# A change to a kernel

A Trainium2 kernel in raw Bass. Each change is traced through the code before it is run; then its result is given, and at the end why.

## The inputs

From the reference program:

~~~python
D_MODEL = 1024
BATCH = 1
SEQ = 256
DEPTH = 1
GRID_W = 64
CTX_LEN = 256
M_HEADS = 8
M_QK_DIM = 64
M_V_DIM = 128
M_QK = M_HEADS * M_QK_DIM
M_V = M_HEADS * M_V_DIM
M_CHUNK = 64
H_HEADS = 8
H_K_DIM = 128
H_V_DIM = 128
H_K = H_HEADS * H_K_DIM
H_V = H_HEADS * H_V_DIM
H_CHUNK = 16
FFN_HIDDEN = 2816
N_MOD = 9
EPS = 1e-6
PROJ_SIZES = (M_QK, M_QK, M_V, M_V, 2 * M_HEADS, 2 * M_HEADS,
              H_K, 2 * H_K, H_V, H_V, D_MODEL, D_MODEL)
DEPTH_2 = 2
D_FF = 2816
NSA_HEADS = 8
NSA_GROUPS = 2
NSA_HPG = NSA_HEADS // NSA_GROUPS
NSA_DH = 64
CMP_BLOCK = 32
CMP_STRIDE = 16
CMP_HIDDEN = 256
SEL_BLOCK = 64
SEL_TOPN = 16
WINDOW = 512
Q_BLOCK = 64
GLA_HEADS = 4
GLA_DK = 128
GLA_DV = 256
GLA_RANK = 16
GLA_TAU = 16.0
GLA_CHUNK = 64
REL_BUCKETS = 32
REL_MAX_DIST = 1024
NEG = -1e30
D_IN = sum(W_IN_SPLITS)
_drawn_inputs = setup_inputs
def setup_inputs(seed=0):
    out = dict(first_inputs(seed))
    for name, value in second_inputs(seed + 1).items():
        if name != "x":
            out[name + "_2"] = value
    return out
def setup_inputs(seed=0):
    import zlib
    import numpy as np
    out = dict(_drawn_inputs(seed))
    spreads = {}
    factors = {'mlstm_norm': 4.247,
     'hgrn_lb_logits': 5.844,
     'hgrn_norm': 2.743,
     'cmp_pos_k_2': 4.309,
     'gla_a_b_2': 2.905,
     'ffn2_norm': 3.015}
    for name, (base, spread) in spreads.items():
        noise = np.random.default_rng([zlib.crc32(name.encode()), seed]).standard_normal(out[name].shape)
        drawn = base * np.exp(spread * noise) if base else spread * noise
        out[name] = jnp.asarray(drawn.astype(out[name].dtype))
    for name, factor in factors.items():
        out[name] = (out[name] * factor).astype(out[name].dtype)
    return out
~~~

## The kernel

This version passes the check below. Parts that the changes do not touch are left out, as marked.

~~~python
import math
import numpy as np
import concourse.bass as bass
from concourse import mybir
from contextlib import ExitStack
F32 = mybir.dt.float32
F32R = mybir.dt.float32r
I32 = mybir.dt.int32
ALU = mybir.AluOpType
ACT = mybir.ActivationFunctionType
AX = mybir.AxisListType
P = 128
D = 1024
KD = D // P
S = 256
ST = S // P
F = 2816
FT = F // P
N = 512
CW = 4
# ... lines 21 to 27 stand in the diff
        def sb(name, shape, dt=F32):
            return ctx.enter_context(nc.sbuf_tensor(name, shape, dt))
        def sem(name):
            return ctx.enter_context(nc.semaphore(name))
        ring = sb("ring", [P, SLOTS, CW, N])
        xT = sb("xT", [P, KD, 2 * S])
        ARENA = 26 * 1024
# ... lines 35 to 37 left out
        def parts(name, at, *shape):
            return nc.alloc_sbuf_tensor_at(name, [P, *shape], F32R, offset=at)
        ring_r = parts("ring_parts", FIRST, SLOTS, CW, N)
        xT_r = parts("xT_parts", AT_XT, KD, 2 * S)
        X = sb("X", [P, 2 * ST, D])
# ... lines 43 to 51 stand in the diff
        ss = sb("ss", [P, 2, 4])
        var = sb("var", [P, 4])
        sd = sb("sd", [P, 4])
        spare = sb("spare", [P, 1])
# ... lines 56 to 62 stand in the diff
            v = arena[0:parts, at:at + size]
            if len(shape) == 2:
                return v.rearrange("p (a b) -> p a b", b=shape[1])
            if len(shape) == 3:
# ... lines 67 to 73 stand in the diff
        xTl_r = parts("xT_low_parts", AT_ARENA + 4 * 13312, KD, 2 * S)
        high = parts("ring_high", AT_ARENA + 4 * 17408, SLOTS, CW * N)
        AT_XN = AT_ARENA + 4 * ARENA + 4 * 2 * ST * D
# ... lines 77 to 82 left out
        both = room(4096, 2, 2, S)
        sil2 = room(5120, 2, S)
        def x_low(nt, k, t_, parts=False):
# ... lines 86 to 88 left out
        H = 8
        wg = room(ARENA - KD * P, KD, P)
# ... lines 91 to 107 left out
        lf = room(15376, 4, 2 * S)
# ... lines 109 to 120 left out
        bF = sb("bF", [P, 33])
# ... lines 122 to 125 left out
        lbl = sb("lbl", [P, 2, 2, H])
# ... lines 127 to 131 left out
        gains2 = sb("gains2", [P, 6, KD])
# ... lines 133 to 162 left out
        pair = [ctx.enter_context(nc.psum_tensor(f"pair{i}", [P, 2, N], F32)) for i in range(4)]
        bank = [pair[i // 2][:, i % 2, :] for i in range(8)]
        acc, trb, misc = bank[0:4], bank[4:6], bank[6:8]
        loaded = [sem(f"chunk_loaded{i}") for i in range(SLOTS)]
        read = [sem(f"chunk_read{i}") for i in range(SLOTS)]
# ... lines 168 to 183 left out
        consts = sem("consts_loaded")
        more_consts = sem("more_consts_loaded")
        acc_full = sem("acc_full")
        evac = [sem(f"evacuated{i}") for i in range(4)]
# ... lines 188 to 193 stand in the diff
        resid = sem("residual_updated")
        squares = sem("squares_of_half_summed")
        var_done = sem("first_half_squares_kept")
# ... lines 197 to 255 left out
        NCH = t["stream"].shape[0]
        block = ctx.enter_context(nc.Block())
        class Count:
            def __init__(self):
                self.block = 0
# ... lines 261 to 271 stand in the diff
            order = []
            for f in range(FT):
                order.append(("up", f))
# ... lines 275 to 279 left out
        def up(v, i, per):
            return v if i is None else v + i * per
        @block.sync
# ... lines 283 to 290 stand in the diff
            for n in range(turns * SLOTS, NCH):
                sp.wait_ge(read[n % SLOTS], n // SLOTS)
                sp.dma_start(ring[:, n % SLOTS], t["stream"][n]).then_inc(loaded[n % SLOTS], 16)
        @block.tensor
        def _(pe):
            c = Count()
            owed = []
            def mm(o, l, r, start, stop, inc=None):
                m = pe.matmul(o, l, r, start=start, stop=stop)
                if inc is not None:
                    m.then_inc(inc, 1)
                elif owed:
                    m.then_inc(owed.pop(), 1)
            def chunk_wait(n, i=None, per=0):
                pe.wait_ge(loaded[n % SLOTS], up(16 * (n // SLOTS + 1), i, 16 * per))
            def bank_wait(n, i=None, per=0):
                if n >= 4:
                    pe.wait_ge(evac[n % 4], up(n // 4, i, per))
# ... lines 309 to 314 left out
            def group_tile(n, ch, first, last, lhs, width, rows=P, i=None, cper=0, nper=0):
                bank_wait(n, i, nper)
                for k in range(KD):
                    if first and k % CW == 0:
                        chunk_wait(ch + k // CW, i, cper)
                    inc = None
                    if k == KD - 1:
                        inc = acc_full
                    elif last and k == CW - 1:
                        inc = read[ch % SLOTS]
                    mm(acc[n % 4][0:rows, 0:width], lhs(k), ring[:, (ch + k // CW) % SLOTS, k % CW, 0:width],
# ... lines 326 to 373 stand in the diff
                        if h == 0:
                            pe.wait_ge(rstd_done, c.rstd + t_ + 1)
                        for j in range(4):
# ... lines 377 to 379 left out
                            if owed and j == 0:
                                m.then_inc(owed.pop(), 1)
# ... lines 382 to 388 left out
            def ffn(nt):
                block_chunk.append(c.chunk)
                T = nt * P
                settled()
                def weights(j, i, width):
                    slot = (c.chunk + j) % SLOTS
                    at = slice(i * width, (i + 1) * width)
                    return ring_r[:, slot].rearrange("p a b -> p (a b)")[:, at], high[:, slot, at]
                def up_tile(j, f):
# ... lines 398 to 400 left out
                    for q in range(4):
                        part, half = divmod(q, 2) if f == 0 else divmod(q, 2)[::-1]
                        if f == 0 and half == 0:
                            pe.wait_ge(x_split, c.split - (0 if part else nt))
                        o = pair[f % 2][:, half, :]
                        for k in range(4 * part, 4 * part + 4):
                            wl, wh = weights(j, 2 * k + half, P)
                            last = half == 1 and k == KD - 1
                            inc = (up4_full if nt == 4 else up_full) if last else None
# ... lines 410 to 421 left out
                def down_tile(j, i):
# ... lines 423 to 428 left out
                    for f, t_, n in passes:
                        gh, gl = (gh4[:, f % 2, :], gl4[:, f % 2, :]) if nt == 4 else (gh2[:, f % 4, :], gl2[:, f % 4, :])
                        if nt == 4 and f == 0 and n == 1 and t_ == 0:
                            pe.wait_ge(prod4_done, c.f + FT)
                        wl, wh = weights(j, 2 * (f % 2) + n, N)
                        ts_ = slice(t_ * P, (t_ + 1) * P)
                        inc = None
                        if f == FT - 1:
                            inc = dn_full
                        elif n == 1 and t_ == nt - 1:
                            inc = g4_read if nt == 4 else g_read
                        mm3(down_bank(nt, t_, n), gh[:, ts_], gl[:, ts_], wl, wh, f == 0, f == FT - 1, inc)
# ... lines 441 to 446 stand in the diff
                c.block += 1
            def down(nt, kt, src):
                for n in range(2):
                    for k in range(kt):
                        q = n * kt + k
                        ch = c.chunk + q // CW
                        if q % CW == 0:
                            chunk_wait(ch)
                        for t_ in range(nt):
                            if k == 0:
                                bank_wait(c.acc + t_)
                            inc = None
                            if k == kt - 1:
                                inc = acc_full
                            elif q % CW == CW - 1 and t_ == nt - 1:
                                inc = read[ch % SLOTS]
                            mm(acc[(c.acc + t_) % 4][:, :], src[:, k, t_ * P:(t_ + 1) * P],
                               ring[:, ch % SLOTS, q % CW, :], k == 0, k == kt - 1, inc)
                            if k == kt - 1 and q % CW == CW - 1 and t_ == nt - 1:
                                owed.append(read[ch % SLOTS])
# ... lines 467 to 473 stand in the diff
                    for n, t_ in enumerate(tiles):
                        group_tile(c.acc, c.chunk, n == 0, n == len(tiles) - 1,
                                   lambda k: src[:, k, t_ * P:(t_ + 1) * P], width)
# ... lines 477 to 484 left out
            def dense_features(lo, hi, jobs=(0, 1, 2, 3), rows=P):
                for m, j in enumerate(jobs):
                    bank_wait(c.acc)
                    last = m == len(jobs) - 1
                    for k in range(KD):
                        if m == 0 and k % CW == 0:
                            chunk_wait(c.chunk + k // CW)
                        inc = acc_full if k == KD - 1 else read[c.chunk % SLOTS] if last and k == CW - 1 else None
# ... lines 493 to 496 left out
                owed.append(read[(c.chunk + 1) % SLOTS])
                c.chunk += 2
# ... lines 499 to 505 stand in the diff
                        m.then_inc(tr_full, 1)
                        c.tr += 1
                pe.wait_ge(tr_out, c.tr)
# ... lines 509 to 682 left out
                def turn(h):
                    pe.wait_ge(ns_w, c.ns + h + 1)
                    if c.ns + h:
                        pe.wait_ge(ns_pa, c.ns + h)
                        pe.wait_ge(ns_pb, c.ns + h)
                    L = Lb[:, h % 2, :]
                    for kind in range(2):
                        for u in range(3):
                            o = kind * 384 + u * P
                            pe.transpose(trb[kind][:, u * P:(u + 1) * P], L[:, o:o + P], ident[:, :])
                    for tt in range(2):
                        m = pe.transpose(trb[tt][0:15, 384:N], L[:, 768 + 16 * tt:783 + 16 * tt], ident[:, :])
                    m.then_inc(ns_t, 1)
# ... lines 696 to 720 left out
            def layer():
# ... lines 722 to 753 left out
                pe.wait_ge(attn_done, c.at)
# ... lines 755 to 789 left out
        def _(act):
            c = Count()
            def step(ins):
                c.seq += 1
                ins.then_inc(act_seq, 1)
# ... lines 795 to 824 stand in the diff
                        act.wait_ge(resid, c.resid - 2 * nt + q + 1)
                    elif source == "products":
                        m = c.acc - 4 + q
                        act.wait_ge(evac[m % 4], m // 4 + 1)
# ... lines 829 to 833 left out
                    if n:
                        c.sd += 1
                        act.wait_ge(var_done, c.sd)
                        act.wait_ge(squares, c.squares)
                        act.activation(sd[:, t_:t_ + 1], ss[:, 1, t_:t_ + 1], ACT.Sqrt,
# ... lines 839 to 844 stand in the diff
                    act.wait_ge(x_turned, c.turned)
                    a, b = a_of(t_), b_of(t_)
# ... lines 847 to 852 left out
            def split(b, j):
                ch = block_chunk[b] + j
                act.wait_ge(loaded[ch % SLOTS], 16 * (ch // SLOTS + 1))
                act.activation(high[:, ch % SLOTS, :],
                               ring[:, ch % SLOTS].rearrange("p a b -> p (a b)"), ACT.Copy).then_inc(high_ready, 1)
            def ffn(nt, then_ffn=False):
                def hidden_high(f):
# ... lines 860 to 862 left out
                    act.activation(gh4[:, f % 2, :], gT[:, f, :], ACT.Copy).then_inc(gh4_done, 1)
                def gate_wide(f):
# ... lines 865 to 867 left out
                    act.activation(sil4[:, f % 2, :], pair[f % 2][:, 0, :], ACT.Silu).then_inc(sil4_done, 1)
                def cross_copy(f):
                    act.wait_ge(up_full, c.f + f + 1)
                    if f >= 2:
                        act.wait_ge(both_done, c.f + f - 1)
                    act.activation(cross[:, f % 2, :, :], pair[f % 2][:, :, S:2 * S], ACT.Copy).then_inc(cross_done, 1)
                def gate(f):
                    act.wait_ge(both_done, c.f + f + 1)
                    if f >= 2:
                        act.wait_ge(g_done, c.f + f - 1)
                    act.activation(sil2[:, f % 2, :], both[:, f % 2, 0, :], ACT.Silu).then_inc(sil_done, 1)
                def ahead(j):
                    if j + 3 < BLOCK:
                        split(c.block, j + 3)
                    elif then_ffn and j + 3 < BLOCK + 2:
                        split(c.block + 1, j + 3 - BLOCK)
                split(c.block, 2)
                for j, (what, i) in enumerate(ffn_order(nt)):
# ... lines 886 to 891 stand in the diff
                            sqrt_table()
                    elif nt == 4:
                        if 2 * i + 2 < FT:
                            hidden_high(2 * i + 2)
# ... lines 896 to 909 stand in the diff
                if nt == 2:
                    c.f += FT
                c.block += 1
                c.resid += 2 * nt
            def mlstm():
# ... lines 915 to 918 left out
                for j in range(4):
                    act.wait_ge(acc_full, c.acc + 1)
                    act.activation(km[:, j, :], acc[c.acc % 4][:, :], ACT.Identity,
                                   bias=bF[:, 4 + j:5 + j]).then_inc(evac[c.acc % 4], 1)
# ... lines 923 to 928 left out
                act.activation(lfr[:, 0:S], lfr[:, 0:S], ACT.Exp, scale=-1.0).then_inc(em_done, 1)
# ... lines 930 to 948 left out
            def lower_bounds():
                act.wait_ge(lb_step, 1)
                act.activation(lbl[:, :, :, :], lbl[:, :, :, :], ACT.Exp).then_inc(lb_step, 1)
# ... lines 952 to 1064 left out
            def layer(l):
# ... lines 1066 to 1076 left out
                for x in range(2):
                    act.wait_ge(acc_full, c.acc + 1)
                    act.activation(hid[:, x, :, 0:30],
                                   acc[c.acc % 4][:, 0:64].rearrange("p (a b) -> p a b", b=32)[:, :, 0:30],
                                   ACT.Silu).then_inc(evac[c.acc % 4], 1)
# ... lines 1082 to 1084 left out
                for g in range(2):
                    for t_ in range(2):
                        act.wait_ge(acc_full, c.acc + 1)
                        act.activation(gm2[:, t_, g * N:(g + 1) * N], acc[c.acc % 4][:, :],
                                       ACT.Sigmoid).then_inc(evac[c.acc % 4], 1)
# ... lines 1090 to 1093 left out
                for j in range(4):
                    act.wait_ge(acc_full, c.acc + 1)
                    act.activation(kh[:, j, 0:S], acc[c.acc % 4][:, 0:S], ACT.Copy).then_inc(evac[c.acc % 4], 1)
# ... lines 1097 to 1101 left out
                def take(dst, n, func=ACT.Copy):
                    act.wait_ge(acc_full, c.acc + 1)
                    g, t_ = divmod(n, 2)
                    act.activation(dst[:, t_, g * N:(g + 1) * N], acc[c.acc % 4][:, :],
                                   func).then_inc(evac[c.acc % 4], 1)
# ... lines 1107 to 1118 left out
                split(c.block, 0)
                split(c.block, 1)
                norm(2, "products", lambda t_: gains2[:, 3 * l + 2, :], lambda t_: None, 2)
# ... lines 1122 to 1132 stand in the diff
            hgrn()
            norm(2, "residual", lambda t_: normA[:, 4, :], lambda t_: modT[:, 32:40, 0], 2)
            ffn(2, True)
# ... lines 1136 to 1141 left out
        def _(dve):
            c = Count()
            def step(ins):
# ... lines 1145 to 1186 stand in the diff
                    dve.tensor_scalar(var[:, t_:t_ + 1], ss[:, 0, t_:t_ + 1], EPS, None,
                                      ALU.add).then_inc(var_done, 1)
                c.squares += 2 * nt
                for t_ in range(nt):
                    c.sd += 1
# ... lines 1192 to 1201 stand in the diff
                    dve.wait_ge(x_whole, c.turned + q + 1)
                    high_, whole = xT_r[:, ks, t_ * P:(t_ + 1) * P], x_low(split, ks, t_)
                    step(dve.tensor_copy(high_, whole))
                    dve.tensor_tensor(out=x_low(split, ks, t_, True), in0=whole, in1=high_,
                                      op=ALU.subtract).then_inc(x_split, 1)
                c.turned += 2 * nt
            def low(b, j):
                slot = (block_chunk[b] + j) % SLOTS
                dve.wait_ge(high_ready, b * BLOCK + j + 1)
                w = ring[:, slot].rearrange("p a b -> p (a b)")
                dve.tensor_tensor(out=ring_r[:, slot].rearrange("p a b -> p (a b)"), in0=w, in1=high[:, slot, :],
                                  op=ALU.subtract).then_inc(low_ready, 1)
            def ffn(nt, update, then_ffn=False):
# ... lines 1215 to 1218 left out
                def ahead(j):
                    if j + 3 < BLOCK:
                        low(c.block, j + 3)
                    elif then_ffn and j + 3 < BLOCK + 2:
                        low(c.block + 1, j + 3 - BLOCK)
# ... lines 1224 to 1231 left out
                def both_sum(f):
                    dve.wait_ge(cross_done, c.f + f + 1)
                    dve.tensor_tensor(out=both[:, f % 2, :, :], in0=pair[f % 2][:, :, 0:S], in1=cross[:, f % 2, :, :],
                                      op=ALU.add).then_inc(both_done, 1)
                def product(f):
                    dve.wait_ge(sil_done, c.f + f + 1)
                    fstep(dve.tensor_tensor(out=gf[:, f % 2, :], in0=sil2[:, f % 2, :], in1=both[:, f % 2, 1, :],
                                            op=ALU.mult))
                    if f >= 4:
                        dve.wait_ge(g_read, c.dn + f - 3)
                    fstep(dve.tensor_copy(gh2[:, f % 4, :], gf[:, f % 2, :]))
                    dve.tensor_tensor(out=gl2[:, f % 4, :], in0=gf[:, f % 2, :], in1=gh2[:, f % 4, :],
                                      op=ALU.subtract).then_inc(g_done, 1)
                low(c.block, 2)
                for j, (what, i) in enumerate(ffn_order(nt)):
# ... lines 1247 to 1252 stand in the diff
                    elif nt == 4:
                        if 2 * i + 2 < FT:
                            hidden_low(2 * i + 2)
# ... lines 1256 to 1265 stand in the diff
                        ahead(j)
                    else:
                        ahead(j)
# ... lines 1269 to 1277 left out
            def gated(slot_of):
                def update(t_, n, src, out_of):
# ... lines 1280 to 1285 left out
                    else:
                        ins.then_inc(evac[out_of % 4], 1)
                        dve.wait_ge(evac[out_of % 4], out_of // 4 + 1)
# ... lines 1289 to 1291 left out
            def evacuate(dst, fn):
                dve.wait_ge(acc_full, c.acc + 1)
                fn(dst, acc[c.acc % 4]).then_inc(evac[c.acc % 4], 1)
                c.acc += 1
            def mlstm():
# ... lines 1297 to 1308 left out
                dve.wait_ge(acc_full, c.acc + 1)
                b = acc[c.acc % 4]
                dve.tensor_scalar(igr, b[0:40, :], bF[0:40, 32:33], None, ALU.add)
                dve.tensor_scalar(zr, b[64:104, :], bF[64:104, 32:33], None,
                                  ALU.add).then_inc(evac[c.acc % 4], 1)
# ... lines 1314 to 1426 left out
            def lower_bounds():
                m = den[:, :, :].rearrange("p a b -> p (a b)")
                dve.tensor_scalar(nbF[:, :], bF[:, :], -1.0, None, ALU.mult)
                step(dve.tensor_tensor(out=lb[:, :, :], in0=lbl[:, :, 0, :], in1=lbl[:, :, 1, :], op=ALU.max))
                dve.tensor_tensor(out=lbl[:, :, :, :].rearrange("p a b c -> p b a c")[:, 0], in0=lbl[:, :, 0, :],
                                  in1=lb[:, :, :], op=ALU.subtract)
                dve.tensor_tensor(out=lbl[:, :, 1, :], in0=lbl[:, :, 1, :], in1=lb[:, :, :],
                                  op=ALU.subtract).then_inc(lb_step, 1)
                dve.wait_ge(lb_step, 2)
                step(dve.tensor_tensor(out=omlb[:, :, :], in0=lbl[:, :, 0, :], in1=lbl[:, :, 1, :], op=ALU.add))
                step(dve.reciprocal(omlb[:, :, :], omlb[:, :, :]))
                step(dve.tensor_tensor(out=lb[:, :, :], in0=lbl[:, :, 0, :], in1=omlb[:, :, :], op=ALU.mult))
                dve.tensor_scalar(omlb[:, :, :], lb[:, :, :], -1.0, 1.0, ALU.mult, ALU.add).then_inc(lb_step, 1)
# ... lines 1440 to 1461 left out
                def collect(l):
                    pair = (trb, misc)[l % 2]
                    c.a += 1
                    dve.wait_ge(lv_a, c.a)
                    if c.p:
                        dve.wait_ge(lv_p, c.p)
                    c.p += 1
                    if LEVELS[l] == P:
                        o = Pl[:, :, 0, P:S] if d == 0 else Pl[:, :, 1, 0:P]
                        dve.tensor_copy(o, pair[0][:, :].rearrange("p (h b) -> p h b", b=P)).then_inc(lv_p, 1)
                    else:
                        for st in range(2):
                            ins = dve.copy_predicated(Pl[:, :, st, st * P:(st + 1) * P],
                                                mask[:, l - 1, :].unsqueeze(1).to_broadcast([P, 4, P]),
                                                pair[st][:, :].rearrange("p (h b) -> p h b", b=P))
                        ins.then_inc(lv_p, 1)
# ... lines 1478 to 1630 left out
            def layer(l):
# ... lines 1632 to 1682 left out
                dve.wait_ge(evac[n % 4], n // 4 + 1)
# ... lines 1684 to 1695 left out
                dve.wait_ge(evac[n % 4], n // 4 + 1)
# ... lines 1697 to 1708 left out
                for g in range(2):
                    for t_ in range(2):
                        part = scratch[:, (2 * g + t_) * N:(2 * g + t_ + 1) * N]
                        cols = slice(g * N, (g + 1) * N)
                        gate = gm2[:, t_, D + g * N:D + (g + 1) * N]
                        evacuate(part, lambda o, b: dve.tensor_tensor(out=o, in0=b[:, :], in1=gate, op=ALU.mult))
                        n = c.acc - 1
                        dve.wait_ge(evac[n % 4], n // 4 + 1)
# ... lines 1717 to 1722 left out
            def block_norm(dst, gain, done):
                for t_ in rstds(2):
                    pass
                for n in range(2):
                    for t_ in range(2):
                        cols = slice(n * N, (n + 1) * N)
# ... lines 1729 to 1739 stand in the diff
            dve.wait_ge(ones_set, 1)
            mlstm()
# ... lines 1742 to 1754 left out
        def _(gp):
# ... lines 1756 to 1766 left out
            gp.dma_start(gateB[:, 1, :], t["fgain"][0:1].to_broadcast([P, D])).then_inc(final_in, 16)
# ... lines 1768 to 1772 left out
            gp.dma_start(TB, bass.AP(t["scratch"].tensor, P - 1, [[H * RW - 1, P], [RW, H], [1, S]])).then_inc(
# ... lines 1774 to 1776 left out
            for n in range(2):
                for t_ in range(2):
                    cols = slice(n * N, (n + 1) * N)
# ... lines 1780 to 1787 stand in the diff
def level_masks():
    p = np.arange(P)
    out = np.zeros((2, P, 7, P), np.float32)
# ... lines 1791 to 1807 left out
def kernel(**inputs):
# ... lines 1809 to 1812 left out
    tiles = []
    def add(w, col_lists):
        for g in groups_of(w, col_lists):
            tiles.extend(g[:, k] for k in range(g.shape[1]))
    halves = [r(0, N), r(N, 2 * N)]
    def add_ffn(w_in, w_out, nt):
        up = [np.concatenate([w_in[:, f * P:(f + 1) * P], w_in[:, F + f * P:F + (f + 1) * P]], 1)
# ... lines 1820 to 1823 left out
        if nt == 2:
            order = []
            for f in range(FT):
                order.append((up, f))
                if f % 2 == 0 and 2 <= f <= FT - 4:
                    order.append((down, f // 2 - 1))
# ... lines 1830 to 1836 stand in the diff
        [0, 512, 512, D, D, 16, 16, D, 2 * D, D, D, D])
    add(w, [Q0 + r(N), K0 + r(N), V0 + r(N), V0 + N + r(N), O0 + r(N), O0 + N + r(N), GM0 + r(N), GM0 + N + r(N)])
# ... lines 1839 to 1867 left out
    wg = np.zeros((D, P), np.float32)
    bg = np.zeros(P, np.float32)
    for n, at in enumerate((I0, I0 + 8, F0, F0 + 8)):
        wg[:, 32 * n:32 * n + 8] = w[:, at:at + 8]
        bg[32 * n:32 * n + 8] = b[at:at + 8]
    bF = np.concatenate([b[Q0:V0], b[HQ0:HI0], bg]).reshape(33, P).T
    bT = np.concatenate([b[V0:I0], b[GM0:GH0], b[GH0:], b[HI0:GM0]])[None]
    stream = np.stack(tiles).reshape(-1, CW, P, N).transpose(0, 2, 1, 3)
    def feat(a):
        return np.moveaxis(a.reshape(*a.shape[:-1], KD, P), -1, 0)
    arrays = {
# ... lines 1879 to 1886 stand in the diff
        "mgain": v["mlstm_norm"],
        "hgain": v["hgrn_norm"],
# ... lines 1889 to 1912 left out
~~~

## The check

Each version is built for the chip and then run in the instruction-level simulator with its race detector on. The run must end, and the outputs must be finite and agree with the reference within bounds. A version can fail by a data race, a semaphore race, a deadlock, NaN or inf, wrong values, a read of memory that it has not written, or a refusal by the build. The simulator fills memory that was never written with NaN and refuses most reads of bytes that still belong to an earlier tile.

## Change 1, to the kernel above

~~~diff
--- before.py
+++ after.py
@@ -21,7 +21,8 @@
 FIRST = 16512
 SLOTS = 4
 EPS = 1e-6
-MODS = (0, 1, 3, 4, 6, 7, 2, 5, 8)
+MODS = ((0, 1), (3, 4), (6, 7), (2, 5), (8,))
+MOD_TILES = 14
 def build(nc, t, out):
     ctx = ExitStack()
     with ctx:
@@ -43,9 +44,8 @@
         xn = sb("xn", [P, 2, D])
         ident = sb("ident", [P, P])
         cT = sb("cT", [P, KD, 2])
-        scT = sb("scT", [P, KD, 2])
         gains = sb("gains", [P, 3, KD])
-        pick = sb("pick", [2, 2, P])
+        pick = sb("pick", [P, 2, P])
         modT = sb("modT", [P, 48, 2])
         normA = sb("normA", [P, 5, KD])
         gateB = sb("gateB", [P, 4, D])
@@ -56,7 +56,7 @@
         rstd = sb("rstd", [P, 4])
         diag = sb("diag", [P, 4, P])
         tmp = sb("tmp", [P, 2, N])
-        modrow = sb("modrow", [2, 2, N])
+        modrow = sb("modrow", [P, 2, N])
         def room(at, *shape, parts=P):
             size = int(np.prod(shape))
             assert at + size <= ARENA
@@ -67,7 +67,9 @@
                 return v.rearrange("p (a b c) -> p a b c", b=shape[1], c=shape[2])
             return v
         gT = room(0, FT, 2 * S)
-        adab = room(0, 18 * N, parts=2)
+        scT = room(16 * N, KD, 32)
+        mod_w = [xn[:, :, :].rearrange("p a (b c) -> p (a b) c", c=N), room(18 * N, CW, N)]
+        adab = [gateB[:, 1 + q // 2, (q % 2) * N:(q % 2 + 1) * N] for q in range(4)] + [tmp[:, 0, :]]
         junk = room(FT * 2 * S, 4, N)
         sil4 = room(FT * 2 * S + D, 2, N)
         xTl = room(13312, KD, 2 * S)
@@ -188,6 +190,14 @@
         tr_full = sem("transposed")
         tr_out = sem("transposed_out")
         sc_done = sem("sc_done")
+        zeroed = sem("unused_rows_zeroed")
+        mod_loaded = [sem(f"modulation_chunk_loaded{i}") for i in range(2)]
+        mod_read = [sem(f"modulation_chunk_read{i}") for i in range(2)]
+        mod_full = sem("modulation_products")
+        mod_row = sem("modulation_rows")
+        mod_turned = sem("modulation_turned")
+        mod_kept = sem("modulation_kept")
+        late_consts = sem("late_consts_loaded")
         bc_full = sem("gate_rows_broadcast")
         bc_out = sem("gate_rows_out")
         mod_done = sem("mod_done")
@@ -261,11 +271,12 @@
                 self.f = self.fstep = self.dn = self.full = self.turn = 0
                 self.chunk = self.acc = self.tr = self.bc = self.resid = self.squares = self.sd = self.rstd = self.turned = self.split = self.seq = 0
                 self.hn = self.y = self.d = self.e = self.g = self.a = self.p = 0
-                self.lf = self.ns = self.layer = self.at = 0
+                self.lf = self.ns = self.layer = self.at = self.mod = 0
         block_chunk = []
         def down_bank(nt, t_, n):
             return bank[4 + t_ if n == 0 else t_] if nt == 4 else bank[4 + 2 * t_ + n]
         BLOCK = FT + FT // 2
+        QUAD = KD
         def ffn_order(nt):
             if nt == 4:
                 return [("up", f) for f in range(FT)] + [("down", i) for i in range(FT // 2)]
@@ -283,8 +294,17 @@
         def _(sp):
             for j in range(SLOTS):
                 sp.dma_start(ring[:, j], t["stream"][j]).then_inc(loaded[j], 16)
-            turns = NCH // SLOTS
-            with sp.Fori(1, turns) as i:
+            turns, whole = NCH // SLOTS, (QUAD + MOD_TILES + 2) // SLOTS + 1
+            for n in range(SLOTS, SLOTS * whole):
+                sp.wait_ge(read[n % SLOTS], n // SLOTS)
+                sp.dma_start(ring[:, n % SLOTS], t["stream"][n]).then_inc(loaded[n % SLOTS], 16)
+                f = n - QUAD - 3
+                if 0 <= f < MOD_TILES:
+                    for s in range(2):
+                        if f:
+                            sp.wait_ge(mod_read[s], f)
+                        sp.dma_start(mod_w[s], t["mods"][2 * f + s]).then_inc(mod_loaded[s], 16)
+            with sp.Fori(whole, turns) as i:
                 for j in range(SLOTS):
                     sp.wait_ge(read[j], i)
                     sp.dma_start(ring[:, j], t["stream"][i * SLOTS + j]).then_inc(loaded[j], 16)
@@ -326,48 +346,58 @@
                        k == 0, k == KD - 1, inc)
                 if last:
                     owed.append(read[(ch + 1) % SLOTS])
+            def quad_part(q, k, w, inc=None):
+                groups = 2 * len(MODS[q])
+                for g in range(groups):
+                    mm(bank[4 + q % 2][32 * g:32 * g + 32, :], scT[:, k, :], w[:, g, :], k == 0, k == KD - 1,
+                       inc if g == groups - 1 else None)
+            def quad_turn(q):
+                pe.wait_ge(mod_row, q + 1)
+                if q:
+                    pe.wait_ge(mod_kept, q)
+                for g in range(4):
+                    rows_ = slice(32 * g, 32 * g + 2)
+                    for j in range(4):
+                        at = 2 * (4 * g + j)
+                        mm(bank[6][:, at:at + 2], modrow[rows_, q % 2, j * P:(j + 1) * P], ident[rows_, rows_],
+                           True, True, mod_turned if (g, j) == (3, 3) else None)
+            def gate_row(n):
+                q, g, r = GATE_ROWS[n][:3]
+                pe.wait_ge(mod_row, q + 1)
+                if n == 0:
+                    pe.wait_ge(mod_kept, 3)
+                    pe.wait_ge(late_consts, LATE_CONSTS)
+                if n >= 2:
+                    pe.wait_ge(bc_out, n - 1)
+                rows_ = slice(32 * g, 32 * g + 2)
+                mm(bank[6 + n % 2][:, :], pick[rows_, r, :], modrow[rows_, q % 2, :], True, True, bc_full)
             def modulation():
                 pe.wait_ge(consts, FIRST_CONSTS)
                 pe.wait_ge(sc_done, 1)
-                def rows_of(g, i=None):
-                    group_tile(c.acc + g, c.chunk + 2 * g, True, True, lambda k: scT[:, k, :], N, 2, i, 2, 1)
-                def turn(g, i=None):
-                    pe.wait_ge(evac[g % 4], up(g // 4 + 1, i, 1))
-                    if g >= 2:
-                        pe.wait_ge(tr_out, up(g - 1, i, 4))
-                    for j in range(4):
-                        m = pe.matmul(trb[g % 2][:, 2 * j:2 * j + 2], modrow[:, g % 2, j * P:(j + 1) * P],
-                                      ident[0:2, 0:2], start=True, stop=True)
-                        if j == 0 and owed:
-                            m.then_inc(owed.pop(), 1)
-                    m.then_inc(tr_full, 1)
-                rows_of(0)
-                for g in range(1, 4):
-                    rows_of(g)
-                    turn(g - 1)
-                with pe.Fori(0, 2) as i:
-                    for g in range(4, 8):
-                        rows_of(g, i)
-                        turn(g - 1, i)
-                turn(11)
-                c.acc += 12
-                c.chunk += 24
-                c.tr += 12
-                def spread(g):
-                    n = c.acc + g
-                    pe.wait_ge(evac[n % 4], n // 4 + 1)
-                    for r in range(2 if g < 2 else 1):
-                        if c.bc >= 2:
-                            pe.wait_ge(bc_out, c.bc - 1)
-                        mm(misc[c.bc % 2][:, :], pick[:, r, :], modrow[:, g % 2, :], True, True, bc_full)
-                        c.bc += 1
-                rows_of(0)
-                for g in range(1, 6):
-                    rows_of(g)
-                    spread(g - 1)
-                spread(5)
-                c.acc += 6
-                c.chunk += 12
+                for k in range(KD):
+                    chunk_wait(c.chunk)
+                    quad_part(0, k, ring[:, c.chunk % SLOTS], mod_full if k == KD - 1 else None)
+                    owed.append(read[c.chunk % SLOTS])
+                    c.chunk += 1
+                quad_turn(0)
+            def beside_up(f):
+                for s in range(2 if f < MOD_TILES else 0):
+                    n = 2 * f + s
+                    q, k = 1 + n // KD, n % KD
+                    if k == 0 and q >= 2:
+                        pe.wait_ge(mod_row, q - 1)
+                    pe.wait_ge(mod_loaded[s], 16 * (f + 1))
+                    if q < 4:
+                        quad_part(q, k, mod_w[s], mod_full if k == KD - 1 else None)
+                    else:
+                        quad_part(q, 2 * k, mod_w[s])
+                        quad_part(q, 2 * k + 1, mod_w[s][:, 2:4, :], mod_full if 2 * k + 1 == KD - 1 else None)
+                    owed.append(mod_read[s])
+                if f in (5, 9):
+                    quad_turn((f - 1) // 4)
+                if f in (13, 15, 17, 19):
+                    gate_row(f - 13)
+                    gate_row(f - 12)
             def norm(nt, for_ffn=False):
                 for h in range(2):
                     for t_ in range(nt):
@@ -441,6 +471,8 @@
                     owed.append(read[(c.chunk + j) % SLOTS])
                 for j, (what, i) in enumerate(ffn_order(nt)):
                     (up_tile if what == "up" else down_tile)(j, i)
+                    if nt == 4 and what == "up":
+                        beside_up(i)
                 c.chunk += BLOCK
                 if nt == 2:
                     c.f += FT
@@ -467,7 +499,7 @@
                     c.acc += nt
                 c.chunk += 2 * kt // CW
             def settled():
-                for n in range(c.acc - 4, c.acc):
+                for n in range(max(c.acc - 4, 0), c.acc):
                     pe.wait_ge(evac[n % 4], n // 4 + 1)
             def dense_tokens(groups, tiles, src, width=N):
                 for g in range(groups):
@@ -499,7 +531,8 @@
             def flips(src, tiles, kt):
                 for t_ in tiles:
                     for u in range(kt // 4):
-                        pe.wait_ge(tr_out, c.tr - 1)
+                        if c.tr >= 2:
+                            pe.wait_ge(tr_out, c.tr - 1)
                         for j in range(4):
                             m = pe.transpose(trb[c.tr % 2][:, j * P:(j + 1) * P],
                                              src[:, t_, (4 * u + j) * P:(4 * u + j + 1) * P], ident[:, :])
@@ -795,30 +828,37 @@
                 act.wait_ge(act_seq, c.seq)
             act.dma_start(cT[:, :, :], t["cT"]).then_inc(consts, 16)
             act.dma_start(ident[:, :], t["ident"]).then_inc(consts, 16)
-            act.dma_start(pick[:, :, :], t["pick"]).then_inc(consts, 16)
-            act.dma_start(adab, t["adab"]).then_inc(consts, 16)
-            act.dma_start(gains[:, :, :], t["gains"]).then_inc(more_consts, 16)
-            act.dma_start(bF[:, :], t["bF"]).then_inc(more_consts, 16)
-            act.dma_start(wg, t["wg"]).then_inc(more_consts, 16)
-            act.dma_start(lbl[:, :, :, :], t["lbl"]).then_inc(more_consts, 16)
-            act.dma_start(gains2[:, :, :], t["gains2"]).then_inc(more_consts, 16)
-            act.dma_start(X[:, 0:2, :], t["x"]).then_inc(more_consts, 16)
-            act.dma_start(X[:, 2:4, :], t["ctx"]).then_inc(more_consts, 16)
             def modulation():
                 act.wait_ge(consts, FIRST_CONSTS)
-                act.activation(scT[:, :, :], cT[:, :, :], ACT.Silu).then_inc(sc_done, 1)
-                c.acc += 12
-                for g in range(6):
-                    for r in range(2 if g < 2 else 1):
-                        act.wait_ge(bc_full, c.bc + 1)
-                        slot = 3 if r else g // 2
-                        act.activation(gateB[:, slot, (g % 2) * N:(g % 2 + 1) * N], misc[c.bc % 2][:, :], ACT.Copy,
-                                       scale=1.0 if slot == 1 else 0.5).then_inc(bc_out, 1)
-                        c.bc += 1
-                c.acc += 6
+                act.wait_ge(zeroed, 1)
+                act.activation(scT[:, :, 0:2], cT[:, :, :], ACT.Silu).then_inc(sc_done, 1)
+                act.dma_start(gains[:, :, :], t["gains"]).then_inc(more_consts, 16)
+                act.dma_start(X[:, 0:2, :], t["x"]).then_inc(more_consts, 16)
+                act.dma_start(X[:, 2:4, :], t["ctx"]).then_inc(more_consts, 16)
+                act.wait_ge(zeroed, 3)
+                for g in range(4):
+                    rows_ = slice(32 * g, 32 * g + 2)
+                    act.dma_start(gateB[rows_, 1:3, :], t["adab"][2 * g:2 * g + 2, 0:4 * N]).then_inc(more_consts, 16)
+                for g in range(2):
+                    act.dma_start(tmp[32 * g:32 * g + 2, 0, :], t["adab"][2 * g:2 * g + 2, 4 * N:5 * N]).then_inc(
+                        late_consts, 16)
+                act.dma_start(pick[:, :, :], t["pick"]).then_inc(late_consts, 16)
+                act.dma_start(bF[:, :], t["bF"]).then_inc(late_consts, 16)
+                act.dma_start(wg, t["wg"]).then_inc(late_consts, 16)
+                act.dma_start(lbl[:, :, :, :], t["lbl"]).then_inc(late_consts, 16)
+                act.dma_start(gains2[:, :, :], t["gains2"]).then_inc(late_consts, 16)
+                sqrt_table()
+            def beside_up(f):
+                if f == 1:
+                    lower_bounds()
+                for n in (f - 14, f - 13) if f in (14, 16, 18, 20) else ():
+                    act.wait_ge(bc_full, n + 1)
+                    slot, half, scale = GATE_ROWS[n][3:]
+                    act.activation(gateB[:, slot, half * N:(half + 1) * N], bank[6 + n % 2][:, :], ACT.Copy,
+                                   scale=scale).then_inc(bc_out, 1)
             def sqrt_table():
                 act.activation(spare[:, :], ident[:, 0:1], ACT.Sqrt)
-            def norm(nt, source, a_of=None, b_of=None, split=0):
+            def norm(nt, source, a_of=None, b_of=None, split=0, ahead=None):
                 for q in range(2 * nt):
                     n, t_ = divmod(q, nt)
                     if source == "residual":
@@ -839,6 +879,8 @@
                                        bias=var[:, t_:t_ + 1]).then_inc(sd_done, 1)
                 if a_of is None:
                     return
+                if ahead:
+                    ahead()
                 for q in range(2 * nt):
                     h, t_ = divmod(q, nt)
                     c.turned += 1
@@ -886,6 +928,7 @@
                     if nt == 4 and what == "up":
                         gate_wide(i)
                         ahead(j)
+                        beside_up(i)
                         if i >= FT - 2:
                             hidden_high(i - FT + 2)
                         if i == FT - 1:
@@ -896,14 +939,11 @@
                         ahead(j)
                         if 2 * i + 3 < FT:
                             hidden_high(2 * i + 3)
-                    elif what == "up" and i < FT - 1:
-                        cross_copy(i)
-                        ahead(j)
-                        gate(i)
                     elif what == "up":
                         cross_copy(i)
                         gate(i)
-                        sqrt_table()
+                        if i == FT - 1:
+                            sqrt_table()
                         ahead(j)
                     else:
                         ahead(j)
@@ -1122,11 +1162,9 @@
                 ffn(2, l == 0)
             modulation()
             act.wait_ge(more_consts, MORE_CONSTS)
-            lower_bounds()
-            sqrt_table()
-            split(0, 0)
+            norm(4, "inputs", lambda t_: normA[:, t_ // 2, :], lambda t_: modT[:, 0:8, t_ // 2], 4,
+                 lambda: split(0, 0))
             split(0, 1)
-            norm(4, "inputs", lambda t_: normA[:, t_ // 2, :], lambda t_: modT[:, 0:8, t_ // 2], 4)
             ffn(4)
             norm(4, "residual", lambda t_: normA[:, 2 + t_ // 2, :], lambda t_: modT[:, 16:24, t_ // 2])
             mlstm()
@@ -1145,42 +1183,41 @@
                 c.seq += 1
                 ins.then_inc(dve_seq, 1)
                 dve.wait_ge(dve_seq, c.seq)
+            def quad_row(q):
+                dve.wait_ge(mod_full, q + 1)
+                if q == 4:
+                    dve.wait_ge(late_consts, LATE_CONSTS)
+                rows_ = 32 * 2 * len(MODS[q])
+                dve.tensor_tensor(out=modrow[0:rows_, q % 2, :], in0=bank[4 + q % 2][0:rows_, :],
+                                  in1=adab[q][0:rows_, :], op=ALU.add).then_inc(mod_row, 1)
+            def quad_keep(q):
+                dve.wait_ge(mod_turned, q + 1)
+                dve.tensor_copy(modT[:, 16 * q:16 * q + 16, :],
+                                bank[6][:, 0:32].rearrange("p (a b) -> p a b", b=2)).then_inc(mod_kept, 1)
+                dve.wait_ge(mod_kept, q + 1)
+                for r in range(2 if q < 2 else 1):
+                    c.mod += 1
+                    dve.scalar_tensor_tensor(out=normA[:, 2 * q + r, :], in0=modT[:, 16 * q + 8:16 * q + 16, r],
+                                             scalar=1.0, in1=gains[:, q, :], op0=ALU.add,
+                                             op1=ALU.mult).then_inc(mod_done, 1)
+                dve.wait_ge(mod_done, c.mod)
             def modulation():
-                dve.wait_ge(consts, FIRST_CONSTS)
-                def row(g, i=None):
-                    n = c.acc + g
-                    dve.wait_ge(acc_full, up(n + 1, i, 4))
-                    a = adab[:, n * N:(n + 1) * N] if i is None else adab[:, bass.ds(i * (4 * N) + n * N, N)]
-                    dve.tensor_tensor(out=modrow[:, n % 2, :], in0=acc[n % 4][0:2, :], in1=a,
-                                      op=ALU.add).then_inc(evac[n % 4], 1)
-                def collect(g, i=None):
-                    dve.wait_ge(tr_full, up(g + 1, i, 4))
-                    at = slice(4 * g, 4 * g + 4) if i is None else bass.ds(i * 16 + 4 * g, 4)
-                    dve.tensor_copy(modT[:, at, :],
-                                    trb[g % 2][:, 0:8].rearrange("p (a b) -> p a b", b=2)).then_inc(tr_out, 1)
-                row(0)
-                for g in range(1, 4):
-                    row(g)
-                    collect(g - 1)
-                with dve.Fori(0, 2) as i:
-                    for g in range(4, 8):
-                        row(g, i)
-                        collect(g - 1, i)
-                collect(11)
-                c.acc += 12
-                c.tr += 12
-                for g in range(6):
-                    if g >= 2:
-                        dve.wait_ge(bc_full, 2 * (g - 1) if g <= 3 else g + 1)
-                    row(g)
-                c.acc += 6
-                dve.wait_ge(tr_out, c.tr)
+                dve.memset(scT[:, :, :], 0.0).then_inc(zeroed, 1)
+                dve.memset(gateB[:, 1:3, :], 0.0).then_inc(zeroed, 1)
+                dve.memset(tmp[:, 0, :], 0.0).then_inc(zeroed, 1)
                 dve.wait_ge(more_consts, MORE_CONSTS)
-                for u, (s, r) in enumerate(((0, 0), (0, 1), (1, 0), (1, 1), (2, 0))):
-                    dve.scalar_tensor_tensor(out=normA[:, u, :], in0=modT[:, (2 * s + 1) * 8:(2 * s + 2) * 8, r],
-                                             scalar=1.0, in1=gains[:, s, :], op0=ALU.add,
-                                             op1=ALU.mult).then_inc(mod_done, 1)
-                dve.wait_ge(mod_done, 5)
+                quad_row(0)
+                quad_keep(0)
+            def beside_up(f):
+                if f == 1:
+                    dve.wait_ge(late_consts, LATE_CONSTS)
+                    lower_bounds()
+                if f in (4, 8, 12):
+                    quad_row(f // 4)
+                if f in (6, 10):
+                    quad_keep((f - 2) // 4)
+                if f == 14:
+                    quad_row(4)
             def rstds(nt):
                 for t_ in range(nt):
                     dve.wait_ge(squares, c.squares + t_ + 1)
@@ -1192,10 +1229,12 @@
                     dve.wait_ge(sd_done, c.sd)
                     step(dve.reciprocal(rstd[:, t_:t_ + 1], sd[:, t_:t_ + 1]))
                     yield t_
-            def norm(nt, split=0):
+            def norm(nt, split=0, ahead=None):
                 for t_ in rstds(nt):
                     dve.tensor_scalar(diag[:, t_, :], ident[:, :], rstd[:, t_:t_ + 1], None,
                                       ALU.mult).then_inc(rstd_done, 1)
+                if ahead:
+                    ahead()
                 for q in range(2 * nt if split else 0):
                     h, t_ = divmod(q, nt)
                     ks = slice(4 * h, 4 * h + 4)
@@ -1247,6 +1286,7 @@
                     if nt == 4 and what == "up":
                         product_wide(i)
                         ahead(j)
+                        beside_up(i)
                         if i >= FT - 1:
                             hidden_low(0)
                             hidden_low(1)
@@ -1256,10 +1296,6 @@
                         ahead(j)
                         if 2 * i + 3 < FT:
                             hidden_low(2 * i + 3)
-                    elif what == "up" and i < FT - 1:
-                        both_sum(i)
-                        ahead(j)
-                        product(i)
                     elif what == "up":
                         both_sum(i)
                         product(i)
@@ -1729,11 +1765,8 @@
                         dve.scalar_tensor_tensor(out=dst[:, t_, cols], in0=X[:, t_, cols], scalar=rstd[:, t_:t_ + 1],
                                                  in1=gain[:, cols], op0=ALU.mult, op1=ALU.mult).then_inc(done, 1)
             modulation()
-            dve.wait_ge(bc_out, 8)
-            lower_bounds()
-            low(0, 0)
+            norm(4, 4, lambda: low(0, 0))
             low(0, 1)
-            norm(4, 4)
             ffn(4, gated(lambda t_: 0 if t_ < 2 else 3))
             norm(4)
             dve.memset(ones[:, :], 1.0).then_inc(ones_set, 1)
@@ -1780,8 +1813,11 @@
                     gp.wait_ge(out_done, 2 * n + t_ + 1)
                     gp.dma_start(out[0, t_ * P:(t_ + 1) * P, cols], xn[:, t_, cols]).then_inc(stored, 16)
             gp.wait_ge(stored, 64)
-FIRST_CONSTS = 16 * 4
+FIRST_CONSTS = 16 * 2
 MORE_CONSTS = 16 * 7
+LATE_CONSTS = 16 * 7
+GATE_ROWS = [(3, h, 0, 0, h, 0.5) for h in range(2)] + [(3, h, 1, 3, h, 0.5) for h in range(2)] + \
+            [(3, 2 + h, 0, 1, h, 1.0) for h in range(2)] + [(4, h, 0, 2, h, 0.5) for h in range(2)]
 LAYER = 16 * 5
 MASK_FLOOR = -1e25
 SEGMENTS = ((0, 128), (128, 384), (384, 512), (512, 768), (768, 775), (784, 799))
@@ -1830,7 +1866,16 @@
             order += [(down, FT // 2 - 2), (down, FT // 2 - 1)]
         for of, i in order:
             tiles.extend(of[i][:, k] for k in range(CW))
-    add(v["ada_w"][0], [m * D + h for m in MODS for h in halves])
+    ada = [np.concatenate([v["ada_w"][0][:, m * D:(m + 1) * D] for m in mods], 1).reshape(KD, P, -1, N)
+           .transpose(0, 2, 1, 3) for mods in MODS]
+    tiles.extend(ada[0].reshape(-1, P, N))
+    mods = np.concatenate([a.reshape(-1, CW, P, N) for a in ada[1:]]).transpose(0, 2, 1, 3)
+    biases = [np.concatenate([v["ada_b"][0][m * D:(m + 1) * D] for m in ms] + [np.zeros(2 * D, np.float32)])[:2 * D]
+              .reshape(4, N) for ms in MODS]
+    pick = np.zeros((P, 2, P), np.float32)
+    for g in range(4):
+        for i in range(2):
+            pick[32 * g + i, i] = 1
     add_ffn(v["ffn1_w_in"][0], v["ffn1_w_out"][0], 4)
     w, b = v["mix_w_in"][0], v["mix_b_in"][0]
     Q0, K0, V0, O0, I0, F0, HQ0, HF0, HI0, HG0, GM0, GH0 = np.cumsum(
@@ -1879,8 +1924,9 @@
         "stream": stream,
         "cT": feat(np.stack([v["c"][0], v["c_ctx"]])).transpose(0, 2, 1),
         "ident": np.eye(P, dtype=np.float32),
-        "pick": np.repeat(np.eye(2, dtype=np.float32)[:, :, None], P, 2),
-        "adab": np.repeat(np.concatenate([v["ada_b"][0][m * D:(m + 1) * D] for m in MODS])[None], 2, 0),
+        "mods": mods,
+        "pick": pick,
+        "adab": np.repeat(np.concatenate(biases, 1), 2, 0),
         "gains": feat(np.stack([v["ffn1_norm"][0], v["mix_norm"][0], v["ffn2_norm"][0]])),
         "bF": bF,
         "bT": bT,
~~~

### Trace

1. Hunks, in order.
- `MODS` becomes five groups and `MOD_TILES = 14` is added.
- `scT` leaves its own tensor for the arena. `pick` and `modrow` get 128 partitions.
- `mod_w` lies on `xn` and on arena floats 9216 to 11264. `adab` lies on `gateB` slots 1 and 2 and on `tmp`.
- Ten semaphores are added.
- SP streams `t["mods"]` between ring chunks.
- PE: `quad_part`, `quad_turn`, `gate_row` and `beside_up`, on banks 4 to 7.
- `settled` and `flips` get guards, since `c.acc` and `c.tr` now start at 0.
- ACT: constants reordered, `lower_bounds` moved to f=1, `split(0,0)` moved inside `norm`, and `ahead` after `gate` in the narrow ffn.
- DVE: the mirror of these. The host packs `mods`, `pick` and `adab`.

2. Constant counts. `consts` gets cT and ident, 32, equal to `FIRST_CONSTS`. `more_consts` gets gains, x, ctx and four `adab` DMAs, 7×16. `late_consts` gets two `tmp` DMAs, pick, bF, wg, lbl and gains2, 7×16. All three agree.

3. Host layout. `ada[0]` is (8,4,128,512), giving 32 tiles, so 8 chunks in which chunk k holds the four column groups. `quad_part(0, k, ring[...])` uses exactly that. `mods` has 8+8+8+4 = 28 entries, and `2 * f + s` for f=0..13 reaches 27. Group 4 has 2 column groups per k, so one entry holds k=2k and 2k+1; `mod_w[s]` and `mod_w[s][:, 2:4, :]` match. `adab` is (8, 2560), and rows 2g and 2g+1 hold group g. Values match.

4. Zero fill. Does a quad product read NaN? `scT` is zeroed, then columns 0:2 are written after `act.wait_ge(zeroed, 1)`. PE waits `sc_done`. Output rows 2..31 of each quadrant are therefore zero. `adab` rows are zeroed and then filled after `zeroed` reaches 3, and `quad_row` reads them after `MORE_CONSTS` (q=4: `LATE_CONSTS`). `modrow[0:rows_]` is written before it is read. No unwritten byte is met.

5. Shared arena. `gT` is floats 0..11264, over `scT` (8192..8448) and `mod_w[1]` (9216..). `gT[:, 16]` starts at 8192, so the first overwrite is the f=16 product. It follows up tile 16, which PE issues after `beside_up(13)`, the last reader. The Trainium skill's TensorE page states that matmuls complete in program order, so up tile 16's completion covers those reads. `junk` starts at 11264 and is clear. The `xn` half is last read at f=13. Lines 77 to 82 may place other views there; `hidden_high(0)` comes only at i=20.

6. SP streaming. `whole` = 24//4+1 = 7, so n runs 4..27 and f = n−11 runs 0..13. At n=11, chunk 7 must have been read: its owed increment is popped by the first matmul of `quad_turn(0)`. Middle trip f=5, n=16: chunk 12 (up tile 4) is released by the first matmul of `beside_up(4)`; `mod_read[1] >= 5` needs the first matmul of up tile 5, whose chunk 13 was issued at n=13. Last trip f=13, n=24: the same shape, then n=25..27. `Fori(7, turns)` continues with `read[j] >= i`. No circle.

7. Could the split of a chunk close one? `ahead(f)` needs chunk 11+f, issued before mod tile f in the same SP iteration. PE's up tile f needs a split from `ahead(f-3)`. The order holds.

8. Banks. The wide up tiles use `pair[f % 2]`, banks 0 to 3. Quads alternate banks 4 and 5; q=2, 3, 4 wait `mod_row` 1, 2, 3, so each bank is read before reuse. Norm's readers are done, since up tile 0 waits for all of `x_split` before `beside_up(0)`. Four groups with `start` share a bank; are their bits cleared by one another? The outputs are `32 * g:32 * g + 32`, different quadrants, and the Trainium skill's PSUM page makes a clear act per bank and quadrant. Closed.

9. `modrow` slots. Row 2 overwrites slot 0 after `quad_keep(0)` waited `mod_turned`. Row 3 at f=12 follows `quad_keep(1)` at f=6; row 4 at f=14 follows `quad_keep(2)` at f=10. Rows q are computed at f=4, 8, 12, 14; turns are at f=5, 9; gate rows 0 and 1 at f=13 need `mod_row` 4 (f=12), `mod_kept` 3 (f=10) and late constants. DVE's f=12 needs no PE work later than up tile 12, issued earlier. No deadlock.

10. Gate rows. Pairs are issued at f=13, 15, 17, 19 and evacuated by ACT at f=14, 16, 18, 20; row n waits `bc_out >= n-1`, so banks 6 and 7 are free. Rows 4 and 5 write slot 1 after rows 0 and 1 of `adab` are consumed; rows 6 and 7 write slot 2 after row 3 is consumed, since `mod_row` was waited. DVE lost `wait_ge(bc_out, 8)`; `dn_full` follows gate row 7, which waited `bc_out >= 6`, covering slots 0 and 3. The f=20 evacuations precede `hidden_high(0)` on ACT, and the down tile consumes that product; its wait is in omitted lines.

11. `quad_turn` rows. For g=0..3 it multiplies from partitions 32g, K=2, into one bank 6. These are different row tiles writing one bank and all quadrants, with no semaphore between them. The skill's PSUM page warns that row tiles may not access one bank at once, with wrong sums at 1 to 2 columns. On silicon this is a genuine hazard. In the check, both accesses are on one queue, at disjoint columns; whether the detector flags that is not settled by the code. This stays open.

12. Operand legality. Start partition 96 occurs for outputs and for `modrow` and `ident`; the TensorE page lists 0/32/64/96. The DMA `gateB[rows_, 1:3, :]` is [2,2,1024] from [2,2048]: equal element counts, different shape. Whether the builder accepts this is not shown. Open as well.

13. Moved work. `lower_bounds` at f=1: DVE waits `LATE_CONSTS`, raises `lb_step` to 1, ACT raises it to 2, each after its own f=1 work. Later ACT reads of bF are ordered through `bc_full`, PE having waited `late_consts`. First-norm `normA` is ordered through DVE's `mod_done` wait, then `rstd_done`. In the narrow ffn, `product(6)` waits `g_read` 3 from down 1 (position 6), split at position 3. It closes.

14. Counters. `c.acc` from 0: `bank_wait` skips n<4, `settled` clips at 0, `flips` guards `c.tr`. The bank phase shifts by two; omitted code using fixed banks cannot be judged.

15. Weighing. No deadlock, stale read or wrong index follows from the printed lines. The riskiest new access is `quad_turn`'s row tiles sharing bank 6, held only by queue order; after it comes the DMA shape. The scT and mod_w overlap with `gT` is closed by PE order before up tile 16. The forecast is a pass, with a bank conflict or a build refusal as the main ways to be wrong.

Verdict before the run: it passes the check (chance of passing: 66 in 100).

### Result

The version failed with a data race.

~~~text
PsumBankConflict: PSUM bank conflict (core 0): PE WRITE(pair3) and the earlier PE WRITE(pair3) both use PSUM bank 6, partitions 0-31, and nothing orders them: the earlier instruction is PE instruction #36 and engine PE is only synchronized with PE instructions through #32. PSUM collision: two Tensor Engine matmuls from different row tiles (stationary operands at SBUF partitions 0 and 32, tiling mode 32x128) write the same PSUM bank quadrant (partitions 0-127 and 0-127) without ordering. The PE array runs different row tiles of one tiling mode concurrently; on trn2 this is NRT error 1004 (PSUM_COLLISION) at 4 or more fp32 columns per matmul and silently wrong sums at 1-2 columns.
Prior Instruction I-257 :  PE Matmult out=[dt.float32@pair3_set+6:[[1024, 128], [1, 2]]] in=[dt.float32@ident_set:[[128, 2], [1, 2]], dt.float32@modrow_set+384:[[1024, 2], [1, 128]]] start_tensor_calc=True stop_tensor_calc=True tile_size=(32, 128) tile_position=(0, 0) 
Current Instruction I-258 :  PE Matmult out=[dt.float32@pair3_set+8:[[1024, 128], [1, 2]]] in=[dt.float32@ident_set+4128:[[128, 2], [1, 2]], dt.float32@modrow_set+32768:[[1024, 2], [1, 128]]] start_tensor_calc=True stop_tensor_calc=True tile_size=(32, 128) tile_position=(32, 0) 
  Fi
~~~

## Trying a fix

Step 11 found this: in `quad_turn`, PE #36 (partition 0) and the following matmul (partition 32) are its 32x128 row tiles in bank 6. Contracting all 128 partitions removes the row tiles; `modrow` is fully written for q=0..2. `gate_row` is already ordered by `bc_out`.

~~~diff
--- before.py
+++ after.py
@@ -360,5 +360,5 @@
                     for j in range(4):
                         at = 2 * (4 * g + j)
-                        mm(bank[6][:, at:at + 2], modrow[rows_, q % 2, j * P:(j + 1) * P], ident[rows_, rows_],
+                        mm(bank[6][:, at:at + 2], modrow[:, q % 2, j * P:(j + 1) * P], ident[:, rows_],
                            True, True, mod_turned if (g, j) == (3, 3) else None)
             def gate_row(n):
~~~

Every turn now uses the same full set of rows, so queue order suffices in bank 6. The identity columns select the same two rows per group, and the other rows of `modrow` are finite zeros from the padded `scT` and `adab`. Counts and semaphores stay as they were. The remaining risk is a second fault later in the run, such as the `gate_row` operands at partition 96 or a left-out use of the arena; a pass is more likely. Chance of passing: 72 in 100.

The patched version passed the check.

The run confirms that the bank 6 conflict is gone and that no other fault shows in the check; the patched version was not run on a chip. The patch cures the fault without a semaphore and keeps all sixteen matmuls of each turn; it gives up only the overlap of the row tiles. Not all "other rows of `modrow`" are zeros: rows 2 to 31 of each quadrant are, but the first two rows of each other group hold real values. Those are finite and meet zeros in the identity columns, so they add nothing to the result. "`gate_row` is already ordered by `bc_out`" holds from n = 2: row 0 enters bank 6 behind `pe.wait_ge(mod_kept, 3)`.

## Why change 1 failed

The deciding rule stands in the Trainium skill's PSUM page: different row tiles of one tiling mode may not write one bank and quadrant unordered, and disjoint columns do not help. Before the change, `turn` used `modrow` on its two partitions and `ident[0:2, 0:2]`, one row tile, so no two of its matmuls could meet in this way.

A chip could return wrong sums: two columns per matmul is the case the page measured as silently wrong sums (this kernel on a chip: not run).

The trace in hindsight. Step 11 reached the pair of accesses and cited the right rule, then left it open: "whether the detector flags that is not settled by the code". Step 15 weakened it to "held only by queue order" and forecast a pass. That wording gives queue order a protection that it does not have, although step 11 had already called the access a genuine hazard on silicon. The printed loop has no wait where g changes. With a race detector in the check, that unordered conflict on every schedule should have decided the forecast.

Step 8's quadrant argument is sound for `quad_part`, whose groups write different quadrants, but does not cover `quad_turn`, which writes all of them.

Step 12's doubt about the `gateB[rows_, 1:3, :]` DMA was no fault: the patched version keeps those lines and passed. `gate_row` also changes row tile, but alternates banks, enters bank 6 after `mod_kept` and waits `bc_out` before reuse.

To carry over. When a change slices matmul operands at partitions 32g, check whether matmuls from different row tiles of one tiling mode write the same PSUM bank and quadrant without a wait or an explicit drain between them; neither PE queue order nor disjoint columns makes that safe on trn2.
